# A change to a kernel

A Trainium2 kernel in Tile. Each change is traced through the code before it is run; then its result is given, and at the end why.

## The inputs

From the reference program:

~~~python
D_MODEL = 1024
BATCH = 1
SEQ = 512
DEPTH = 2
POOL_WINDOWS = (2, 4, 8, 16)
POOL_GROUP = 64
POOL_WIDTH = POOL_GROUP * len(POOL_WINDOWS)
ATTN_HEADS = 4
ATTN_HEAD_DIM = 64
ATTN_WIDTH = ATTN_HEADS * ATTN_HEAD_DIM
IDX_HEADS = 8
IDX_DIM = 64
TOPK_MAX = 256
Q_BLOCK = 128
HGRN_HEADS = 4
HGRN_EXPAND = 128
HGRN_HEAD_V = 128
HGRN_KW = HGRN_HEADS * HGRN_EXPAND
HGRN_VW = HGRN_HEADS * HGRN_HEAD_V
HGRN_CHUNK = 64
KEY_MAX = 1.0 - 1e-6
REL_BUCKETS = 32
REL_MAX_DIST = 128
D_FF = 2816
N_SUB = 3
DN_ALPHA = (2 * DEPTH) ** 0.25
DN_BETA = (8 * DEPTH) ** -0.25
LN_EPS = 1e-5
RMS_EPS = 1e-6
MIX_WIDTH = POOL_WIDTH + ATTN_WIDTH + HGRN_VW
MIX_IN_WIDTHS = (POOL_WIDTH, ATTN_WIDTH, ATTN_WIDTH, ATTN_WIDTH, IDX_HEADS * IDX_DIM, IDX_DIM, IDX_HEADS,
                 HGRN_KW, HGRN_KW, HGRN_VW, HGRN_VW, 3 * D_MODEL)
MIX_IN_WIDTH = sum(MIX_IN_WIDTHS)
MIX_SPLITS = tuple(int(s) for s in np.cumsum(MIX_IN_WIDTHS)[:-1])
kernel_name = 'hybrid_pool_dsa_hgrn2_block'
def setup_inputs(seed: int = 0) -> dict:
    key = jax.random.key(seed)
    ks = jax.random.split(key, 16)
    f32 = jnp.float32
    def n(k, shape):
        return jax.random.normal(k, shape, f32)
    x = n(ks[0], (BATCH, SEQ, D_MODEL))
    c = n(ks[1], (BATCH, D_MODEL))
    w_ada = n(ks[2], (DEPTH, D_MODEL, N_SUB * 3 * D_MODEL)) * (0.3 * D_MODEL ** -0.5)
    b_ada = 0.01 * n(ks[3], (DEPTH, N_SUB * 3 * D_MODEL))
    ln_g = 1.0 + 0.02 * n(ks[4], (DEPTH, N_SUB, D_MODEL))
    ln_b = 0.02 * n(ks[5], (DEPTH, N_SUB, D_MODEL))
    ffn_w_in = n(ks[6], (DEPTH, 2, D_MODEL, 2 * D_FF)) * D_MODEL ** -0.5
    ffn_w_out = n(ks[7], (DEPTH, 2, D_FF, D_MODEL)) * (DN_BETA * D_FF ** -0.5)
    mix_w_in = n(ks[8], (DEPTH, D_MODEL, MIX_IN_WIDTH)) * D_MODEL ** -0.5
    pool_w = n(ks[9], (DEPTH, len(POOL_WINDOWS), POOL_GROUP, POOL_GROUP)) * POOL_GROUP ** -0.5
    pool_scale = 1.0 + 0.02 * n(ks[10], (DEPTH, POOL_WIDTH))
    rel_bias = 0.5 * n(ks[11], (REL_BUCKETS, ATTN_HEADS))
    hgrn_lb = 1.0 + 0.1 * n(ks[12], (DEPTH, HGRN_KW))
    hgrn_norm_g = 1.0 + 0.02 * n(ks[13], (DEPTH, HGRN_VW))
    row_scale = jnp.concatenate([jnp.full((POOL_WIDTH,), POOL_WIDTH ** -0.5, f32),
                                 jnp.full((ATTN_WIDTH,), ATTN_WIDTH ** -0.5, f32),
                                 jnp.full((HGRN_VW,), HGRN_VW ** -0.5, f32)])
    w_branch = n(ks[14], (DEPTH, MIX_WIDTH, D_MODEL)) * row_scale[None, :, None]
    w_out = n(ks[15], (DEPTH, D_MODEL, D_MODEL)) * (DN_BETA * D_MODEL ** -0.5)
    return {'x': x, 'c': c, 'w_ada': w_ada, 'b_ada': b_ada, 'ln_g': ln_g, 'ln_b': ln_b,
            'ffn_w_in': ffn_w_in, 'ffn_w_out': ffn_w_out, 'mix_w_in': mix_w_in,
            'pool_w': pool_w, 'pool_scale': pool_scale, 'rel_bias': rel_bias,
            'hgrn_lb': hgrn_lb, 'hgrn_norm_g': hgrn_norm_g, 'w_branch': w_branch, 'w_out': w_out}
def setup_inputs(seed=0):
    import zlib
    import numpy as np
    out = dict(_drawn_inputs(seed))
    spreads = {}
    factors = {'b_ada': 5.652,
     'pool_scale': 8.0,
     'hgrn_lb': 8.0,
     'hgrn_norm_g': 28.593,
     'rel_bias': 3.987}
    for name, (base, spread) in spreads.items():
        noise = np.random.default_rng([zlib.crc32(name.encode()), seed]).standard_normal(out[name].shape)
        drawn = base * np.exp(spread * noise) if base else spread * noise
        out[name] = __import__('jax').numpy.asarray(drawn.astype(out[name].dtype))
    for name, factor in factors.items():
        out[name] = (out[name] * factor).astype(out[name].dtype)
    return out
~~~

## The kernel

This version passes the check below. Parts that the changes do not touch are left out, as marked.

~~~python
import math
from contextlib import ExitStack
import numpy as np
import concourse.bass as bass
import concourse.tile as tile
from concourse import mybir
from concourse._compat import with_exitstack
F32 = mybir.dt.float32
F32R = mybir.dt.float32r
U8 = mybir.dt.uint8
AF = mybir.ActivationFunctionType
ALU = mybir.AluOpType
AX = mybir.AxisListType
P = 128
D = 1024
T = 512
DEPTH = 2
DFF = 2816
KT = D // P
NTOK = T // P
NFF = DFF // P
NH = 4
IH = 8
SLOTS = 75
ALPHA = (2 * DEPTH) ** 0.25
LN_EPS = 1e-5
RMS_EPS = 1e-6
KEY_MAX = 1.0 - 1e-6
IDX_SCALE = (64 ** -0.5) * (8 ** -0.5)
TOPK = 128
HALVES = (slice(0, 64), slice(64, 128))
ADA_EVERY = 17000.0
NEG = -1e30
FAR = -3.0e38
MARK = -3.4e38
BW = 640
C_A, C_Q, C_V, C_QI, C_KI, C_HQ, C_HF, C_HI, C_HG, C_G = 0, 256, 768, 1024, 1536, 1608, 2120, 2632, 3144, 3656
K_ID, K_SUM, K_CM, K_RS, K_RC, K_IW, K_OH = 0, 128, 256, 768, 1280, 1312, 1314
K_MK = K_OH + BW
K_END = K_MK + P + 2 * 256
def shape_constants():
# ... lines 42 to 46 left out
    k[:, K_RS:K_RS + T] = (np.arange(T) % 8 != 0)[None, :]
    for g, w in enumerate((2, 4, 8, 16)):
        r = slice(64 * (g % 2), 64 * (g % 2) + 64)
        k[r, K_RC + 16 * (g // 2):K_RC + 16 * (g // 2) + 16] = 1.0 / np.minimum(np.arange(1, 17), w)
# ... lines 51 to 59 left out
    for n, w in enumerate((8, 16)):
        right = p[(p // w) % 2 == 1]
        lv = (p[:, None] // (2 * w) == right[None, :] // (2 * w)) & ((p[:, None] // w) % 2 == 0)
        m[:, P + 256 * n:P + 256 * (n + 1)] = np.tile(lv, (1, 4))
    return k
class Task:
    def __init__(self, gen, t):
        self.gen, self.t, self.want, self.done = gen, t, None, False
class Pace:
    SLACK = {"V": 2500.0, "S": 2500.0, "G": 4000.0}
    MARGIN = 700.0
    def __init__(self, tc):
        self.tc = tc
        self.clk = {"PE": 0.0, "V": 0.0, "S": 0.0, "G": 0.0}
        self.tasks, self.cur, self.free, self.ticks = [], None, 4, 0
    def cost(self, e, op, n, f32):
        if e == "PE":
            return 147.0 if op == "transpose" else (4.0 * n if f32 else max(n, 256)) / 2.4
        if e == "V":
            return 65.0 + n / (1.92 if op in ("tensor_scalar", "tensor_copy") else 0.96)
        if e == "S":
            return 190.0 + n / 1.4
        return 90.0 + n * (1.0 if op == "tensor_scalar" else 2.2)
    def op(self, e, name, aps, f32, ins):
        n = max(math.prod(a.shape[1:]) for a in aps)
        t0 = self.cur.t if self.cur else self.clk["PE"]
        end = max(self.clk[e], t0) + self.cost(e, name, n, f32)
        self.clk[e] = end
        if self.cur:
            self.cur.t = end + 100.0
            if e == "PE":
                self.tc.keep_in_program_order(ins)
    def spawn(self, gen, delay=0.0):
        task = Task(gen, self.clk["PE"] + delay)
        self.tasks.append(task)
        return task
    def ready(self, task):
        if task.want == "PE":
            return self.clk["PE"] >= task.t + self.MARGIN
        if task.want == "bank":
            return self.free > 0
        if task.want is None:
            return True
        if task.want == "tick":
            return self.ticks > task.seen
        if callable(task.want):
            return task.want()
        return self.clk[task.want] <= self.clk["PE"] + self.SLACK[task.want]
    def step(self, task):
        self.cur = task
        try:
            task.want, task.seen = next(task.gen), self.ticks
        except StopIteration:
            task.done = True
            self.tasks.remove(task)
        self.cur = None
    def tick(self):
        if self.cur is None:
            self.ticks += 1
            for task in list(self.tasks):
                while not task.done and self.ready(task):
                    self.step(task)
    def join(self, *tasks):
        while not all(t.done for t in tasks):
            self.tick()
            if not all(t.done for t in tasks):
                self.clk["PE"] += 200.0
class Paced:
    def __init__(self, pace, eng, name):
        self.pace, self.eng, self.name = pace, eng, name
    def __getattr__(self, op):
        f = getattr(self.eng, op)
        def call(*a, **k):
            ins = f(*a, **k)
            if op != "dma_start":
                out = [k["out"] if "out" in k else a[0]]
                if self.name != "PE":
                    out += [v for v in (*a, *k.values()) if hasattr(v, "shape")]
                self.pace.op(self.name, op, out, self.name == "PE" and a[1].dtype == F32, ins)
            return ins
        return call
@with_exitstack
def kernel_body(
# ... lines 143 to 146 left out
    w_ada: bass.AP,
    b_ada: bass.AP,
    ln_g: bass.AP,
    ln_b: bass.AP,
# ... lines 151 to 155 left out
    rel_bias: bass.AP,
    hgrn_lb: bass.AP,
    hgrn_norm_g: bass.AP,
    w_branch: bass.AP,
# ... lines 160 to 162 left out
):
    nc = tc.nc
    pace = Pace(tc)
    V, S, G, PE = (Paced(pace, e, n) for e, n in ((nc.vector, "V"), (nc.scalar, "S"), (nc.gpsimd, "G"), (nc.tensor, "PE")))
    cp = ctx.enter_context(tc.tile_pool(name="cp", bufs=1))
    wp = ctx.enter_context(tc.tile_pool(name="wp", bufs=SLOTS))
    rp = ctx.enter_context(tc.tile_pool(name="rp", bufs=2))
    hp = ctx.enter_context(tc.tile_pool(name="hp", bufs=3))
    sp = ctx.enter_context(tc.tile_pool(name="sp", bufs=8))
    mp = ctx.enter_context(tc.tile_pool(name="mp", bufs=2))
    pm = ctx.enter_context(tc.tile_pool(name="pm", bufs=4, space=bass.MemoryType.PSUM))
    pq = ctx.enter_context(tc.tile_pool(name="pq", bufs=4, space=bass.MemoryType.PSUM))
    dp = ctx.enter_context(tc.tile_pool(name="dp", bufs=1, space=bass.MemoryType.DRAM))
    def slot(name, dt=F32):
        return wp.tile([P, T], dt, name=name, tag="w")
    def bank(name):
        return pm.tile([P, 512], F32, name=name, tag="mm")
    def sbank(name):
        return pq.tile([P, 512], F32, name=name, tag="sm")
    def claim(name):
        while pace.free == 0:
            yield "bank"
        pace.free -= 1
        return sbank(name)
    def drop():
        pace.free += 1
    def small(w, name):
        return sp.tile([P, w], F32, name=name, tag="s%d" % w)
    kc = cp.tile([P, K_OH], F32, name="kc")
    nc.sync.dma_start(kc[:, 0:K_CM], consts[:, 0:K_CM])
    ident = kc[:, K_ID:K_ID + P]
    cm = kc[:, K_CM:K_CM + T]
    rs_mask = kc[:, K_RS:K_RS + T]
    mk = cp.tile([P, P + 512], U8, name="mk")
    mhalf = cp.tile([P, 4], F32, name="mhalf")
    V.memset(mhalf, -0.5)
    ones = cp.tile([P, 1], F32, name="ones")
    V.memset(ones, 1.0)
    def load_masks():
        nc.sync.dma_start(kc[:, K_CM:K_OH], consts[:, K_CM:K_OH])
        for o in (0, 320):
            mf = slot("mf")
            nc.sync.dma_start(mf[:, 0:320], consts[:, K_MK + o:K_MK + o + 320])
            G.tensor_copy(mk[:, o:o + 320], mf[:, 0:320])
    def rows_T(srcs, n, dst):
        r = slot("rows")
        o = 0
        for ap, m in srcs:
            nc.sync.dma_start(r[o:o + m, 0:P], ap)
            o += m
        def turn():
            ps = sbank("ps_rows")
            PE.transpose(ps[:, 0:n], r[0:n, 0:P], ident[0:n, 0:n])
            tc.keep_in_program_order(V.tensor_copy(dst, ps[:, 0:n]))
        return turn
    condT = cp.tile([P, 8], F32, name="condT")
    rows_T([(c.rearrange("o (r p) -> (o r) p", p=P), 8)], 8, condT)()
    S.activation(condT, condT, AF.Silu)
    badaT = cp.tile([P, 144], F32, name="badaT")
    parT = cp.tile([P, 20], F32, name="parT")
    psT, ngT, lbT = parT[:, 0:4], parT[:, 4:12], parT[:, 12:20]
    def early_params():
        turns = [rows_T([(b_ada[l:l + 1].rearrange("l (r p) -> (l r) p", p=P), 72)], 72, badaT[:, 72 * l:72 * l + 72])
                 for l in range(DEPTH)]
        turns.append(rows_T([(pool_scale.rearrange("l (r p) -> (l r) p", p=P), 4),
                (hgrn_norm_g.rearrange("l (r p) -> (l r) p", p=P), 8),
                (hgrn_lb.rearrange("l (r p) -> (l r) p", p=P), 8)], 20, parT))
        return turns
    modT = {}
    def load_raw(src, k, w, name):
        r = rp.tile([P, k, w], F32, name=name, tag="raw")
        nc.sync.dma_start(r, src.rearrange("(k p) c -> p k c", p=P))
        return r
    def ada_chunk(l, j, q, red):
        acc = slot("ada_acc")
        c0 = j * 3072 + q * 512
        raw = []
        def load():
            k = len(raw)
            if k < KT:
                raw.append(slot("ada_raw"))
                tc.keep_in_program_order(nc.sync.dma_start(raw[k], w_ada[l, k * P:k * P + P, c0:c0 + 512]))
        for k in range(3):
            load()
        t = pace.clk["PE"] + 3000.0
        yield lambda: pace.clk["PE"] >= t
        for k in range(KT):
            load()
            yield "V"
            if k == 0:
                V.tensor_scalar(acc, raw[k], condT[:, 0:1], None, op0=ALU.mult)
            else:
                V.scalar_tensor_tensor(acc, raw[k], condT[:, k:k + 1], acc, op0=ALU.mult, op1=ALU.add)
        tr = slot("ada_tr")
# ... lines 257 to 259 left out
    def ada_sum(l, j, q0, n, red):
        if (l, j) not in modT:
            modT[l, j] = mp.tile([P, 24], F32, name="modT", tag="modT", bufs=4)
# ... lines 263 to 268 left out
        for g in range(4):
            r = slice(32 * g, 32 * g + 32)
            V.tensor_tensor(modT[l, j][r, q0 * 4:(q0 + n) * 4], sums[r, g], badaT[r, o:o + 4 * n], op=ALU.add)
        drop()
    def gate_bc(l, j):
        g = small(8, "gt")
        V.tensor_scalar(g, modT[l, j][:, 16:24], 0.5, 0.5, op0=ALU.mult, op1=ALU.add)
        yield "PE"
        ps = yield from claim("ps_gt")
        PE.transpose(ps[0:8, 0:P], g, ident)
        row = mp.tile([8, P], F32, name="grow", tag="grow")
        S.activation(row, ps[0:8, 0:P], AF.Copy)
        drop()
        d = dp.tile([1, D], F32, name="gd_%d_%d" % (l, j))
        G.dma_start(d.rearrange("o (r p) -> (o r) p", p=P), row)
        gate_d[l, j] = d
    gate_d, ada_t, ada_at = {}, {}, [0.0]
    def ada(l, j, qs):
        red = mp.tile([P, 64], F32, name="red", tag="red")
        q0 = qs[0]
        for q in qs:
            yield lambda: pace.clk["PE"] >= ada_at[0]
            ada_at[0] = pace.clk["PE"] + ADA_EVERY
            yield from ada_chunk(l, j, q, red[:, (q - q0) * 16:(q - q0) * 16 + 16])
            if q in (3, 5):
                yield from ada_sum(l, j, q0, q + 1 - q0, red)
                q0 = 4
        yield from gate_bc(l, j)
    def bcast(row, name):
        res = []
        for h in range(2):
            b = slot(name)
            nc.sync.dma_start(b, row[:, h * 512:h * 512 + 512].broadcast_to([P, 512]))
            res.append(b)
        return res
    def split(src, shape):
        hi = hp.tile(shape, F32R, name="whi", tag="hi")
        lo = hp.tile(shape, F32R, name="wlo", tag="lo")
        S.activation(hi, src, AF.Copy)
        V.tensor_tensor(lo, src, hi.bitcast(F32), op=ALU.subtract)
        return hi, lo
    def split_slot(src, name):
        hi, lo = slot(name + "h", F32R), slot(name + "l", F32R)
        S.activation(hi, src, AF.Copy)
        V.tensor_tensor(lo, src, hi.bitcast(F32), op=ALU.subtract)
        return hi, lo
    def split_rows(src):
        return tuple(zip(*(split_slot(src[:, i], "wk") for i in range(2))))
    def row(w, i, cs):
        return w[i][:, cs] if isinstance(w, tuple) else w[:, i, cs]
    def mm3(ps, st, mv, first, last):
        (sh, sl), (mh, ml) = st, mv
        PE.matmul(ps, sh, mh, start=first, stop=False)
        PE.matmul(ps, sh, ml, start=False, stop=False)
        PE.matmul(ps, sl, mh, start=False, stop=last)
        pace.tick()
    def proj_T(wt, xs, ps, k0=0, nk=KT, tok=slice(0, T)):
        for k in range(k0, k0 + nk):
            mm3(ps, (wt[0][:, k], wt[1][:, k]), (xs[k][0][:, tok], xs[k][1][:, tok]), k == k0, k == k0 + nk - 1)
    def once(f):
        got = []
        def get():
            if not got:
                got.append(f())
            return got[0]
        return get
    def col_units(Wd, c0, n, fns, w=256, raw=None):
        for o in range(0, n, w):
            r = (lambda: raw) if raw is not None else once(lambda o=o: load_raw(Wd[:, c0 + o:c0 + o + min(w, n - o)], KT, min(w, n - o), "raw"))
            for u in range(0, min(w, n - o), P):
                cw = min(P, n - o - u)
                yield (lambda r=r, u=u, cw=cw: split(r()[:, :, u:u + cw], [P, KT, cw])), fns[(o + u) // P]
    def row_units(pairs, nk, Wd, n, w, consume, tail=4):
        for dh in range(n):
            ps, held = [], []
            for k0 in range(0, nk, 4):
                kn = min(4, nk - k0)
                r = once(lambda k0=k0, kn=kn, dh=dh: load_raw(Wd[k0 * P:(k0 + kn) * P, dh * w:dh * w + w], kn, w, "raw_d"))
                for o in range(0, kn, 2):
                    def mm(wt, kb=k0 + o, dh=dh, ps=ps, held=held):
                        if not ps:
                            ps += [bank("ps_d") for _ in range(NTOK)]
                        held.append((kb, wt))
                        if nk - tail <= kb < nk - 2:
                            return
                        for t in range(NTOK):
                            tt = slice(t * P, t * P + P)
                            for kb_, (hi, lo) in held:
                                for i in range(2):
                                    ah, al = pairs[kb_ + i]
                                    mm3(ps[t][:, 0:w], (ah[:, tt], al[:, tt]), (row(hi, i, slice(0, w)), row(lo, i, slice(0, w))), kb_ + i == 0, kb_ + i == nk - 1)
                            if kb == nk - 2:
                                consume(dh, t, ps[t])
                        held.clear()
                    kept = n > 1 and dh == n - 1 and k0 + o >= nk - tail
                    yield (lambda r=r, o=o, kept=kept: split_rows(r()[:, o:o + 2]) if kept else split(r()[:, o:o + 2], [P, 2, w])), mm
    xt = [[None, None] for _ in range(NTOK)]
    def load_x(q):
        for t in range(NTOK):
            if q % 2 == 0:
                xt[t][q // 2] = slot("x")
            c0 = q % 2 * 256
            tc.keep_in_program_order(nc.sync.dma_start(xt[t][q // 2][:, c0:c0 + 256], x[0, t * P:t * P + P, q * 256:q * 256 + 256]))
    modT[0, 0] = mp.tile([P, 24], F32, name="modT", tag="modT", bufs=4)
    gb0 = cp.tile([P, 8], F32, name="gb0")
    raw0 = {}
    def pairs0(a):
        return a.rearrange("p (n c) -> p n c", n=2)
    def load_first(q):
        for k in range(KT):
            raw0[q, k] = slot("ada0")
            tc.keep_in_program_order(nc.sync.dma_start(pairs0(raw0[q, k]),
                                                       pairs0(w_ada[0, k * P:k * P + P, 0:2 * D])[:, :, 256 * q:256 * q + 256]))
    def ada_first(q):
        pin = tc.keep_in_program_order
        acc = slot("ada_acc")
        def chain():
            for k in range(KT):
                pin(V.tensor_scalar(acc, raw0[q, k], condT[:, k:k + 1], None, op0=ALU.mult) if k == 0 else
                    V.scalar_tensor_tensor(acc, raw0[q, k], condT[:, k:k + 1], acc, op0=ALU.mult, op1=ALU.add))
        def finish():
            ps, mod = sbank("ps_ada"), modT[0, 0]
            for r in range(4):
                pin(PE.matmul(ps[:, r:r + 1], acc[:, r * P:r * P + P], ones, start=True, stop=True))
            pin(V.tensor_tensor(pairs0(mod[:, 0:16])[:, :, 2 * q:2 * q + 2], pairs0(ps[:, 0:4]),
                                pairs0(badaT[:, 0:16])[:, :, 2 * q:2 * q + 2], op=ALU.add))
            pin(V.tensor_scalar(gb0[:, 2 * q:2 * q + 2], mod[:, 8 + 2 * q:10 + 2 * q], 1.0, None, op0=ALU.add))
        return chain, finish
    load_first(0)
    param_turns = early_params()
    lnT = cp.tile([P, 96], F32, name="lnT")
    omlb = cp.tile([P, 8], F32, name="omlb")
    def late_params():
        load_masks()
        rows_T([(ln_g.rearrange("l j (r p) -> (l j r) p", p=P), 48), (ln_b.rearrange("l j (r p) -> (l j r) p", p=P), 48)], 96, lnT)()
        pin = tc.keep_in_program_order
        mx, e, sm = small(4, "lbm"), small(8, "lbe"), small(4, "lbs")
        pin(V.tensor_tensor(mx, lbT[:, 0:4], lbT[:, 4:8], op=ALU.max))
        for l in range(DEPTH):
            pin(V.tensor_tensor(e[:, 4 * l:4 * l + 4], lbT[:, 4 * l:4 * l + 4], mx, op=ALU.subtract))
        pin(S.activation(e, e, AF.Exp))
        pin(V.tensor_tensor(sm, e[:, 0:4], e[:, 4:8], op=ALU.add))
        pin(V.reciprocal(sm, sm))
        for l in range(DEPTH):
            pin(V.tensor_tensor(e[:, 4 * l:4 * l + 4], e[:, 4 * l:4 * l + 4], sm, op=ALU.mult))
        pin(V.tensor_tensor(sm, e[:, 0:4], e[:, 4:8], op=ALU.add))
        pin(V.tensor_tensor(omlb[:, 4:8], sm, e[:, 0:4], op=ALU.subtract))
        pin(V.tensor_tensor(omlb[:, 0:4], e[:, 0:4], e[:, 0:4], op=ALU.subtract))
        pin(V.tensor_scalar(omlb, omlb, -1.0, 1.0, op0=ALU.mult, op1=ALU.add))
    bias_r = dp.tile([NH, BW], F32, name="bias_r")
    bias_d = dp.tile([NH, P * BW], F32, name="bias_d")
    def make_bias():
        oh = [slot("oh"), slot("oh2")]
        nc.sync.dma_start(oh[0][0:32, :], consts[0:32, K_OH:K_OH + 512])
        nc.sync.dma_start(oh[1][0:32, 0:P], consts[0:32, K_OH + 512:K_OH + 640])
        rb = mp.tile([32, NH], F32, name="rb", tag="rb", bufs=1)
        nc.sync.dma_start(rb, rel_bias)
        pace.cur.t += 5000.0
        for n, (o, w) in enumerate(((0, 512), (512, 128))):
            yield "PE"
            ps = yield from claim("ps_rb")
            PE.matmul(ps[0:NH, 0:w], rb, oh[n][0:32, 0:w], start=True, stop=True)
            sb = slot("rbo")
            S.activation(sb[0:NH, 0:w], ps[0:NH, 0:w], AF.Copy)
            drop()
            nc.sync.dma_start(bias_r[:, o:o + w], sb[0:NH, 0:w])
        for h in range(NH):
            nc.sync.dma_start(bias_d[h].rearrange("(p f) -> p f", f=BW), bias_r[h:h + 1, :].broadcast_to([P, BW]))
    def prep_scales(l, j):
        gb = small(16, "gb")
        mod = modT[l, j]
        o = (l * 3 + j - 1) * 8
        V.scalar_tensor_tensor(gb[:, 0:8], mod[:, 8:16], 1.0, lnT[:, o:o + 8], op0=ALU.add, op1=ALU.mult)
        V.scalar_tensor_tensor(gb[:, 8:16], mod[:, 8:16], 1.0, lnT[:, 48 + o:56 + o], op0=ALU.add, op1=ALU.mult)
        V.tensor_tensor(gb[:, 8:16], gb[:, 8:16], mod[:, 0:8], op=ALU.add)
        return gb
    def prep_half(gb, xs, half, ks=range(KT)):
        for k2 in ks[::2]:
# ... lines 447 to 449 left out
            for k in (k2, k2 + 1):
                for t in range(2):
                    PE.transpose(ps[:, (k - k2) * 256 + t * P:(k - k2) * 256 + t * P + P],
                                 xt[2 * half + t][k // 4][:, (k % 4) * P:(k % 4) * P + P], ident)
            for k in (k2, k2 + 1):
                hm = mp.tile([P, 256], F32, name="hm", tag="hm", bufs=4)
                pv = ps[:, (k - k2) * 256:(k - k2) * 256 + 256]
                if k % 2:
                    S.activation(hm, pv, AF.Identity, scale=gb[:, k:k + 1], bias=gb[:, 8 + k:9 + k])
                else:
                    V.tensor_scalar(hm, pv, gb[:, k:k + 1], gb[:, 8 + k:9 + k], op0=ALU.mult, op1=ALU.add)
                hh, ll = (a[:, half * 256:half * 256 + 256] for a in xs[k])
                S.activation(hh, hm, AF.Copy)
                V.tensor_tensor(ll, hm, hh.bitcast(F32), op=ALU.subtract)
            drop()
            pace.cur.t = t0
    nxt = {}
    def begin_next(l, j, half):
        l, j = (l, j + 1) if j < 2 else (l + 1, 0)
        if l == DEPTH:
            return
        if half == 0:
            if (l, j) in ada_t:
                pace.join(ada_t[l, j])
            xs = [(slot("xh", F32R), slot("xl", F32R)) for _ in range(KT)]
            nxt[l, j] = [xs, prep_scales(l, j)]
        xs, gb = nxt[l, j][0:2]
        nxt[l, j].append(pace.spawn(prep_half(gb, xs, half), max(0.0, max(pace.clk["V"], pace.clk["G"]) - pace.clk["PE"])))
    def entry(l, j, xs, units, evict):
        ws, pss = [], []
        def first(wt, i):
            if i == 0:
                xs.extend(nxt[l, j][0])
                pace.join(nxt[l, j][2])
            ws.append(wt)
            pss.append(bank("ps_e"))
            m = wt[0].shape[2]
            proj_T(wt, xs, pss[i][0:m, 0:256], tok=slice(0, 256))
            if i == len(units) - 1:
                pace.join(nxt[l, j][3])
                for n, w in enumerate(ws):
                    m = w[0].shape[2]
                    proj_T(w, xs, pss[n][0:m, 256:512], tok=slice(256, 512))
                    evict(n, pss[n])
        for i, (sp_, _) in enumerate(units):
            yield sp_, (lambda wt, i=i: first(wt, i))
    def entry0(xs, Wd, raws, evict):
        pin = tc.keep_in_program_order
        rawx = [[slot("rawx").rearrange("p (k c) -> p k c", k=4) for _ in range(2)] for _ in range(2)]
        def load_w(q):
            rows = slice(256 * q, 256 * q + 256)
            for o, r in zip((0, DFF), raws):
                pin(nc.sync.dma_start(r[:, 2 * q:2 * q + 2], Wd[rows, o:o + 256].rearrange("(k p) c -> p k c", p=P)))
            for o, r in zip((256, DFF + 256), rawx):
                pin(nc.sync.dma_start(r[q // 2][:, q % 2 * 2:q % 2 * 2 + 2], Wd[rows, o:o + P].rearrange("(k p) c -> p k c", p=P)))
        load_x(0)
        load_w(0)
        for q in range(1, 4):
            load_first(q)
            load_x(q)
            load_w(q)
        pss = [bank("ps_e") for _ in range(4)] + [sbank("ps_e") for _ in range(2)]
        xs.extend((slot("xh", F32R), slot("xl", F32R)) for _ in range(KT))
        ws = []
        for n in range(3):
            ws.append([(a[:, 0:4], a[:, 4:8]) for a in (hp.tile([P, KT, P], F32R, name="w" + t, tag=t) for t in ("hi", "lo"))])
        for n in range(3):
            ws.append([[slot("we", F32R).rearrange("p (k c) -> p k c", k=4) for _ in range(2)] for _ in range(2)])
        steps = [ada_first(q) for q in range(4)]
        pxs = {}
        def transposed(k):
            pxs[k] = sbank("ps_x")
            for t in range(NTOK):
                pin(PE.transpose(pxs[k][:, t * P:t * P + P], xt[t][k // 4][:, (k % 4) * P:(k % 4) * P + P], ident))
        def modulated(q):
            for k in (2 * q, 2 * q + 1):
                a = slot("hm")
                pin(S.activation(a, pxs[k], AF.Identity, scale=gb0[:, k:k + 1], bias=modT[0, 0][:, k:k + 1]))
                pin(S.activation(xs[k][0], a, AF.Copy))
                pin(V.tensor_tensor(xs[k][1], a, xs[k][0].bitcast(F32), op=ALU.subtract))
        def weights(q):
            kr = slice(q % 2 * 2, q % 2 * 2 + 2)
            for n, (hi, lo) in enumerate(ws):
                src = raws[n % 2][:, 2 * q:2 * q + 2, n // 2 * P:n // 2 * P + P] if n < 4 else rawx[n % 2][q // 2][:, kr]
                pin(S.activation(hi[q // 2][:, kr], src, AF.Copy))
                pin(V.tensor_tensor(lo[q // 2][:, kr], src, hi[q // 2][:, kr].bitcast(F32), op=ALU.subtract))
        def products(k, ns):
            for n in ns:
                hi, lo = (a[k // 4][:, k % 4] for a in ws[n])
                for i, (a, b) in enumerate(((hi, xs[k][0]), (lo, xs[k][0]), (hi, xs[k][1]))):
                    pin(PE.matmul(pss[n], a, b, start=k == 0 and i == 0, stop=k == KT - 1 and i == 2))
        steps[0][0]()
        for turn in param_turns:
            turn()
        steps[0][1]()
        transposed(0)
        transposed(1)
        for q in range(4):
            modulated(q)
            weights(q)
            if q < 3:
                steps[q + 1][0]()
            products(2 * q, range(6))
            products(2 * q + 1, range(3))
            if q < 3:
                steps[q + 1][1]()
                transposed(2 * q + 2)
                transposed(2 * q + 3)
            products(2 * q + 1, range(3, 6))
        for n in range(6):
            evict(n, pss[n])
        late_params()
    def affine(l, j):
        l, j = (l, j - 1) if j else (l - 1, 2)
        if l < 0:
            return
        gr = bcast(ln_g[l, j:j + 1], "lng")
        br = bcast(ln_b[l, j:j + 1], "lnb")
        yield
        for h in range(2):
            for t in range(NTOK):
                for r, op in ((gr, ALU.mult), (br, ALU.add)):
                    tc.keep_in_program_order(V.tensor_tensor(xt[t][h], xt[t][h], r[h], op=op))
                yield
    def beside(units, gen):
        def go(mm):
            def f(wt):
                mm(wt)
                next(gen, None)
            return f
        for sp_, mm in units:
            yield sp_, go(mm)
    def finish(t, mv, rstd, gr, br):
        nb = small(1, "nb")
        V.scalar_tensor_tensor(nb, mv[:, 0:1], -1.0, rstd, op0=ALU.mult, op1=ALU.mult)
        a, b = xt[t]
        S.activation(b, b, AF.Identity, scale=rstd, bias=nb)
        e = V if t == NTOK - 1 else G
        e.tensor_tensor(b, b, gr[1], op=ALU.mult)
        V.scalar_tensor_tensor(a, a, mv[:, 0:1], gr[0], op0=ALU.subtract, op1=ALU.mult)
        V.scalar_tensor_tensor(a, a, rstd, br[0], op0=ALU.mult, op1=ALU.add)
        e.tensor_tensor(b, b, br[1], op=ALU.add)
        for h in range(2):
            nc.sync.dma_start(out[0, t * P:t * P + P, h * 512:h * 512 + 512], xt[t][h])
    def residual_norm(l, j):
        stats, gate, fin = {}, [], []
        final = l == DEPTH - 1 and j == 2
        def consume(dh, t, ps):
            if not gate:
                gate.extend(bcast(gate_d.pop((l, j)), "gate"))
            if t not in stats:
                stats[t] = mp.tile([P, 2, 6], F32, name="stats", tag="stats", bufs=4)
                if final and not fin:
                    fin.extend((bcast(ln_g[l, j:j + 1], "lng"), bcast(ln_b[l, j:j + 1], "lnb")))
            tmp = slot("tmp")
            V.tensor_tensor(tmp, ps, gate[dh], op=ALU.mult)
            V.scalar_tensor_tensor(xt[t][dh], xt[t][dh], ALPHA, tmp, op0=ALU.mult, op1=ALU.add)
            V.bn_stats(out=stats[t][:, dh, :], in_=xt[t][dh])
            if dh == 1:
                mv = small(2, "mv")
# ... lines 610 to 616 left out
                for h in range(2):
                    V.tensor_scalar(xt[t][h], xt[t][h], mv[:, 0:1], rstd, op0=ALU.subtract, op1=ALU.mult)
                if t % 2:
                    begin_next(l, j, t // 2)
        return consume
    def ffn(l, f, background):
        j = 2 * f
        xs, hT, gate_ps = [], [], {}
        W1, W2 = ffn_w_in[l, f], ffn_w_out[l, f]
        def evict(n, ps):
            if n == 0:
                background()
            if n % 2 == 0:
                gate_ps[n // 2] = ps
                return
            s = slot("s")
            S.activation(s, gate_ps.pop(n // 2), AF.Silu)
            V.tensor_tensor(s, s, ps, op=ALU.mult)
            hT.append(split_slot(s, "h"))
        def run(n):
            def mm(wt):
                ps = bank("ps_f")
                proj_T(wt, xs, ps)
                evict(n, ps)
            return mm
        units = []
        raws = (None, None) if l + j else [rp.tile([P, KT, 256], F32, name="raw", tag="raw") for _ in range(2)]
        for i in (range(0, NFF, 2) if l + j else range(3, NFF, 2)):
            m = min(2, NFF - i)
            g, u = (list(col_units(W1, o + i * P, m * P, [run(2 * (i + a) + b) for a in range(m)])) for b, o in enumerate((0, DFF)))
            units += [v for pair in zip(g, u) for v in pair]
        if l + j:
            yield from entry(l, j, xs, units[0:3], evict)
        else:
            entry0(xs, W1, raws, evict)
        yield from units[3 if l + j else 0:]
        yield from beside(row_units(hT, NFF, W2, 2, 512, residual_norm(l, j), 6), affine(l, j))
    def mixer(l):
        xs = []
        W = mix_w_in[l]
        st = {}
        kiT, qiT, qT, kT, iv, hq, ya, yb, yc = [], [], [], [], [], {}, [], [], []
        tasks = {}
        def run(fn):
            def mm(wt):
                ps = bank("ps_m")
                m = wt[0].shape[2]
                proj_T(wt, xs, ps[0:m])
                fn(ps)
            return mm
        def take_ki(ps):
            wi, kh, kl = slot("wi"), slot("kih", F32R), slot("kil", F32R)
            S.activation(wi[64:72], ps[64:72], AF.Copy)
            for r in HALVES:
                S.activation(kh[r], ps[0:64], AF.Copy)
            for r in HALVES:
                V.tensor_tensor(kl[r], ps[0:64], kh[0:64].bitcast(F32), op=ALU.subtract)
            kiT.extend((wi, kh, kl))
            st["wiN"] = mp.tile([P, NTOK, IH], F32, name="wiN", tag="wiN")
        def take_qi(ps):
            for o, r in enumerate(HALVES):
                q = slot("qiT", F32R)
                S.activation(q[r], ps[r], AF.Copy)
                V.tensor_tensor(q[HALVES[1 - o]], ps[r], q[r].bitcast(F32), op=ALU.subtract)
                qiT.append(q)
            if len(qiT) == IH:
                tasks["idx"] = pace.spawn(indexer(st, *kiT, qiT), 600.0)
        def take_qk(n, ps):
            if n < 2:
                for o, r in enumerate(HALVES):
                    q = slot("qT", F32R)
                    S.activation(q[r], ps[r], AF.Copy, scale=0.125)
                    V.scalar_tensor_tensor(q[HALVES[1 - o]], ps[r], 0.125, q[r].bitcast(F32), op0=ALU.mult, op1=ALU.subtract)
                    qT.append(q)
                return
            for r in HALVES:
                kh, kl = slot("kh", F32R), slot("kl", F32R)
                for r2 in HALVES:
                    S.activation(kh[r2], ps[r], AF.Copy)
                for r2 in HALVES:
                    V.tensor_tensor(kl[r2], ps[r], kh[r].bitcast(F32), op=ALU.subtract)
                kT.append((kh, kl))
            if n == 3:
                tasks["att"] = pace.spawn(attention(l, qT, kT, st, tasks["idx"], yb))
        def take_v(dh, t, ps):
            if t == 0:
                st["v"] = [slot("vN"), slot("vN2")]
            S.activation(st["v"][t // 2][:, (t % 2) * 256:(t % 2) * 256 + 256], ps[:, 0:256], AF.Copy)
        def take_i(dh, t, ps):
            v = slot("iv")
            S.activation(v, ps, AF.Copy)
            iv.append(v)
        def take_h(kind, h, ps):
            o = slot("hproj")
            S.activation(o, ps, AF.Sigmoid if kind == "f" else AF.Silu, scale=-1.0 if kind == "f" else 1.0)
            hq[kind, h] = o
            if kind == "f":
                tasks[h] = pace.spawn(hgrn_head(l, h, hq["q", h], o, hq["g", h], iv, yc), 600.0)
        def take_a(g2, ps):
            a = slot("a")
            S.activation(a, ps, AF.Copy)
            tasks["a", g2] = pace.spawn(pool_branch(l, g2, a, ya), 600.0)
        gates = {}
        def take_g(d, b, ps):
            g = slot("gate")
            S.activation(g, ps, AF.Tanh, scale=0.5)
            gates[d, b] = g
        merged, ys, aff = [], [], affine(l, 1)
        def branch(d):
            def mm(wt):
                if not ys:
                    pace.join(*tasks.values())
                    ys.extend(ya + yb + [y for _, y in sorted(yc, key=lambda y: y[0])])
                m = None
                for b, (k0, nk) in enumerate(((0, 2), (2, 2), (4, 4))):
                    ps = bank("ps_br")
                    proj_T(wt, ys, ps, k0=k0, nk=nk)
# ... lines 734 to 737 left out
                    m = g
                merged.append(split_slot(m, "mg"))
                next(aff)
            return mm
        def gate_units(i):
            for b in range(3):
                yield from col_units(W, C_G + b * D + i * 256, 256,
                                     [run(lambda ps, d=2 * i + o, b=b: take_g(d, b, ps)) for o in range(2)])
        first = list(col_units(W, C_KI, 72, [None])) + list(col_units(W, C_QI, 512, [run(take_qi)] * 4))
        yield from entry(l, 1, xs, first[0:3], lambda n, ps: take_ki(ps) if n == 0 else take_qi(ps))
        yield from first[3:]
        yield from row_units(xs, KT, W[:, C_HI:C_HI + 512], 1, 512, take_i)
        for h2 in range(2):
            for kind, base in (("q", C_HQ), ("g", C_HG), ("f", C_HF)):
                yield from col_units(W, base + h2 * 256, 256,
                                     [run(lambda ps, kind=kind, h=2 * h2 + o: take_h(kind, h, ps)) for o in range(2)])
        yield from col_units(W, C_A, 256, [run(lambda ps, g2=g2: take_a(g2, ps)) for g2 in range(2)])
        yield from row_units(xs, KT, W[:, C_V:C_V + 256], 1, 256, take_v)
        yield from col_units(W, C_Q, 512, [run(lambda ps, n=n: take_qk(n, ps)) for n in range(4)])
        yield from gate_units(0)
        yield from gate_units(1)
        for i in range(4):
            yield from col_units(w_branch[l], i * 256, 256, [branch(2 * i), branch(2 * i + 1)])
            if i + 2 < 4:
                yield from gate_units(i + 2)
        yield from beside(row_units(merged, KT, w_out[l], 2, 512, residual_norm(l, 1), 6), aff)
    def indexer(st, wi, kh, kl, qiT):
        t0 = pace.cur.t
# ... lines 766 to 773 left out
        for b in range(1, NTOK):
            w = (b + 1) * P
            sc = sel[b]
            for h in range(IH):
# ... lines 778 to 780 left out
                ps = yield from claim("ps_sc")
                for i, kk in enumerate((kh, kl)):
                    PE.matmul(ps[:, 0:w], qiT[h][:, b * P:b * P + P], kk[:, 0:w], start=i == 0, stop=i == 1)
                r = slot("relu")
                S.activation(r[:, 0:w], ps[:, 0:w], AF.Relu)
                drop()
                V.scalar_tensor_tensor(sc[:, 0:w], r[:, 0:w], st["wiN"][:, b, h:h + 1], cm[:, T - w:T] if h == 0 else sc[:, 0:w],
                                       op0=ALU.mult, op1=ALU.add)
        for r in range(TOPK // 8):
# ... lines 790 to 798 left out
    def hgrn_head(l, h, qf, sg, sgate, iv, yc):
        om = omlb[:, 4 * l + h:4 * l + h + 1]
        A = slot("lf")
        yield "V"
        V.tensor_scalar(A, sg, om, KEY_MAX, op0=ALU.mult, op1=ALU.min)
        S.activation(A, A, AF.Ln, scale=-1.0, bias=1.0)
# ... lines 805 to 807 left out
        V.tensor_tensor_scan(A, rs_mask, A, 0.0, op0=ALU.mult, op1=ALU.add)
# ... lines 809 to 812 left out
        S.activation(Ek, Eq, AF.Exp, scale=-1.0)
        S.activation(Eq, Eq, AF.Exp)
        yield "V"
        V.tensor_tensor(Eq, Eq, qf, op=ALU.mult)
        V.tensor_tensor(Ek, Ek, key, op=ALU.mult)
# ... lines 818 to 830 left out
        def halves(a, m):
            return a.rearrange("p (b two m) -> p b two m", two=2, m=m)
# ... lines 833 to 898 left out
        on = slot("on")
# ... lines 900 to 910 left out
    def pool_branch(l, g2, a, ya):
# ... lines 912 to 927 left out
        pw = mp.tile([P, P], F32, name="pw", tag="pw")
# ... lines 929 to 934 left out
        PE.matmul(pp, pw, d, start=True, stop=True)
        y = slot("yap")
        S.activation(y, pp, AF.Copy, scale=psT[:, 2 * l + g2:2 * l + g2 + 1])
# ... lines 938 to 1000 left out
                def chain():
                    if l == 0:
                        yield from ada(0, 0, (4, 5))
                        yield from make_bias()
                    yield from ada(l, 1, range(6))
                ada_t[l, 1] = pace.spawn(chain())
                def after():
                    yield lambda: ada_t[l, 1].done
                    yield from ada(l, 2, range(6))
# ... lines 1010 to 1013 left out
    def trunk():
        for l in range(DEPTH):
            yield from ffn(l, 0, background(l, 0))
            yield from mixer(l)
            yield from ffn(l, 1, background(l, 1))
    held = None
# ... lines 1020 to 1023 left out
        held = (wt, mm)
    held[1](held[0])
_INS = ['x', 'c', 'w_ada', 'b_ada', 'ln_g', 'ln_b', 'ffn_w_in', 'ffn_w_out', 'mix_w_in', 'pool_w', 'pool_scale',
        'rel_bias', 'hgrn_lb', 'hgrn_norm_g', 'w_branch', 'w_out']
_OUTS = [((1, 512, 1024), 'float32')]
def kernel(**inputs):
# ... lines 1030 to 1036 left out
    for name, a in arrays.items():
        args.append(nc.dram_tensor(name, a.shape, mybir.dt.from_np(a.dtype), kind="ExternalInput").ap())
    for i, (shape, dtype) in enumerate(_OUTS):
        dt = mybir.dt.from_np(np.dtype(dtype))
        args.append(nc.dram_tensor(f"out_{i}_dram", shape, dt, kind="ExternalOutput").ap())
# ... lines 1042 to 1047 left out
~~~

## The check

Each version is built for the chip and then run in the instruction-level simulator with its race detector on. The run must end, and the outputs must be finite and agree with the reference within bounds. A version can fail by a data race, a semaphore race, a deadlock, NaN or inf, wrong values, a read of memory that it has not written, or a refusal by the build. The simulator fills memory that was never written with NaN and refuses most reads of bytes that still belong to an earlier tile. Tile gives a tile its slot at its first write; tiles of one tag take their slots in the order in which the code first writes them, while other ready work may be reordered; a deadlock over slots is found when the kernel is built.

## Change 1, to the kernel above

~~~diff
--- before.py
+++ after.py
@@ -204,11 +204,11 @@
             mf = slot("mf")
             nc.sync.dma_start(mf[:, 0:320], consts[:, K_MK + o:K_MK + o + 320])
             G.tensor_copy(mk[:, o:o + 320], mf[:, 0:320])
-    def rows_T(srcs, n, dst):
+    def rows_T(srcs, n, dst, queue=nc.sync):
         r = slot("rows")
         o = 0
         for ap, m in srcs:
-            nc.sync.dma_start(r[o:o + m, 0:P], ap)
+            queue.dma_start(r[o:o + m, 0:P], ap)
             o += m
         def turn():
             ps = sbank("ps_rows")
@@ -222,11 +222,11 @@
     parT = cp.tile([P, 20], F32, name="parT")
     psT, ngT, lbT = parT[:, 0:4], parT[:, 4:12], parT[:, 12:20]
     def early_params():
-        turns = [rows_T([(b_ada[l:l + 1].rearrange("l (r p) -> (l r) p", p=P), 72)], 72, badaT[:, 72 * l:72 * l + 72])
+        turns = [rows_T([(b_ada[l:l + 1].rearrange("l (r p) -> (l r) p", p=P), 72)], 72, badaT[:, 72 * l:72 * l + 72], nc.gpsimd)
                  for l in range(DEPTH)]
         turns.append(rows_T([(pool_scale.rearrange("l (r p) -> (l r) p", p=P), 4),
                 (hgrn_norm_g.rearrange("l (r p) -> (l r) p", p=P), 8),
-                (hgrn_lb.rearrange("l (r p) -> (l r) p", p=P), 8)], 20, parT))
+                (hgrn_lb.rearrange("l (r p) -> (l r) p", p=P), 8)], 20, parT, nc.gpsimd))
         return turns
     modT = {}
     def load_raw(src, k, w, name):
@@ -363,12 +363,12 @@
                     kept = n > 1 and dh == n - 1 and k0 + o >= nk - tail
                     yield (lambda r=r, o=o, kept=kept: split_rows(r()[:, o:o + 2]) if kept else split(r()[:, o:o + 2], [P, 2, w])), mm
     xt = [[None, None] for _ in range(NTOK)]
-    def load_x(q):
+    def load_x(q, queue=nc.sync):
         for t in range(NTOK):
             if q % 2 == 0:
                 xt[t][q // 2] = slot("x")
             c0 = q % 2 * 256
-            tc.keep_in_program_order(nc.sync.dma_start(xt[t][q // 2][:, c0:c0 + 256], x[0, t * P:t * P + P, q * 256:q * 256 + 256]))
+            tc.keep_in_program_order(queue.dma_start(xt[t][q // 2][:, c0:c0 + 256], x[0, t * P:t * P + P, q * 256:q * 256 + 256]))
     modT[0, 0] = mp.tile([P, 24], F32, name="modT", tag="modT", bufs=4)
     gb0 = cp.tile([P, 8], F32, name="gb0")
     raw0 = {}
@@ -394,13 +394,14 @@
                                 pairs0(badaT[:, 0:16])[:, :, 2 * q:2 * q + 2], op=ALU.add))
             pin(V.tensor_scalar(gb0[:, 2 * q:2 * q + 2], mod[:, 8 + 2 * q:10 + 2 * q], 1.0, None, op0=ALU.add))
         return chain, finish
+    param_turns = early_params()
     load_first(0)
-    param_turns = early_params()
     lnT = cp.tile([P, 96], F32, name="lnT")
     omlb = cp.tile([P, 8], F32, name="omlb")
     def late_params():
         load_masks()
         rows_T([(ln_g.rearrange("l j (r p) -> (l j r) p", p=P), 48), (ln_b.rearrange("l j (r p) -> (l j r) p", p=P), 48)], 96, lnT)()
+    def lower_bounds():
         pin = tc.keep_in_program_order
         mx, e, sm = small(4, "lbm"), small(8, "lbe"), small(4, "lbs")
         pin(V.tensor_tensor(mx, lbT[:, 0:4], lbT[:, 4:8], op=ALU.max))
@@ -496,14 +497,14 @@
     def entry0(xs, Wd, raws, evict):
         pin = tc.keep_in_program_order
         rawx = [[slot("rawx").rearrange("p (k c) -> p k c", k=4) for _ in range(2)] for _ in range(2)]
-        def load_w(q):
+        def load_w(q, queue=nc.sync):
             rows = slice(256 * q, 256 * q + 256)
             for o, r in zip((0, DFF), raws):
-                pin(nc.sync.dma_start(r[:, 2 * q:2 * q + 2], Wd[rows, o:o + 256].rearrange("(k p) c -> p k c", p=P)))
+                pin(queue.dma_start(r[:, 2 * q:2 * q + 2], Wd[rows, o:o + 256].rearrange("(k p) c -> p k c", p=P)))
             for o, r in zip((256, DFF + 256), rawx):
-                pin(nc.sync.dma_start(r[q // 2][:, q % 2 * 2:q % 2 * 2 + 2], Wd[rows, o:o + P].rearrange("(k p) c -> p k c", p=P)))
-        load_x(0)
-        load_w(0)
+                pin(queue.dma_start(r[q // 2][:, q % 2 * 2:q % 2 * 2 + 2], Wd[rows, o:o + P].rearrange("(k p) c -> p k c", p=P)))
+        load_x(0, nc.scalar)
+        load_w(0, nc.scalar)
         for q in range(1, 4):
             load_first(q)
             load_x(q)
@@ -522,46 +523,58 @@
             for t in range(NTOK):
                 pin(PE.transpose(pxs[k][:, t * P:t * P + P], xt[t][k // 4][:, (k % 4) * P:(k % 4) * P + P], ident))
         def modulated(q):
-            for k in (2 * q, 2 * q + 1):
+            lows = [lambda lo=lo, src=src, hi=hi: pin(V.tensor_tensor(lo, src, hi.bitcast(F32), op=ALU.subtract)) for hi, lo, src in parts[q]]
+            for f in lows[0:3]:
+                f()
+            for i, k in enumerate((2 * q, 2 * q + 1)):
                 a = slot("hm")
                 pin(S.activation(a, pxs[k], AF.Identity, scale=gb0[:, k:k + 1], bias=modT[0, 0][:, k:k + 1]))
                 pin(S.activation(xs[k][0], a, AF.Copy))
                 pin(V.tensor_tensor(xs[k][1], a, xs[k][0].bitcast(F32), op=ALU.subtract))
+                if i == 0:
+                    for f in lows[3:]:
+                        f()
+        parts = {}
         def weights(q):
             kr = slice(q % 2 * 2, q % 2 * 2 + 2)
+            parts[q] = []
             for n, (hi, lo) in enumerate(ws):
                 src = raws[n % 2][:, 2 * q:2 * q + 2, n // 2 * P:n // 2 * P + P] if n < 4 else rawx[n % 2][q // 2][:, kr]
-                pin(S.activation(hi[q // 2][:, kr], src, AF.Copy))
-                pin(V.tensor_tensor(lo[q // 2][:, kr], src, hi[q // 2][:, kr].bitcast(F32), op=ALU.subtract))
+                h, l = hi[q // 2][:, kr], lo[q // 2][:, kr]
+                pin(S.activation(h, src, AF.Copy))
+                parts[q].append((h, l, src))
         def products(k, ns):
-            for n in ns:
-                hi, lo = (a[k // 4][:, k % 4] for a in ws[n])
-                for i, (a, b) in enumerate(((hi, xs[k][0]), (lo, xs[k][0]), (hi, xs[k][1]))):
-                    pin(PE.matmul(pss[n], a, b, start=k == 0 and i == 0, stop=k == KT - 1 and i == 2))
+            for j in range(3):
+                for n in ns:
+                    hi, lo = (a[k // 4][:, k % 4] for a in ws[n])
+                    a, b = ((hi, xs[k][0]), (lo, xs[k][0]), (hi, xs[k][1]))[j]
+                    pin(PE.matmul(pss[n], a, b, start=k == 0 and j == 0, stop=k == KT - 1 and j == 2))
         steps[0][0]()
         for turn in param_turns:
             turn()
-        steps[0][1]()
         transposed(0)
         transposed(1)
+        steps[0][1]()
+        weights(0)
         for q in range(4):
             modulated(q)
-            weights(q)
             if q < 3:
+                weights(q + 1)
                 steps[q + 1][0]()
             products(2 * q, range(6))
-            products(2 * q + 1, range(3))
+            products(2 * q + 1, range(4 if q < 3 else 6))
             if q < 3:
-                steps[q + 1][1]()
                 transposed(2 * q + 2)
                 transposed(2 * q + 3)
-            products(2 * q + 1, range(3, 6))
+                steps[q + 1][1]()
+                products(2 * q + 1, range(4, 6))
         for n in range(6):
             evict(n, pss[n])
         late_params()
     def affine(l, j):
         l, j = (l, j - 1) if j else (l - 1, 2)
         if l < 0:
+            lower_bounds()
             return
         gr = bcast(ln_g[l, j:j + 1], "lng")
         br = bcast(ln_b[l, j:j + 1], "lnb")
~~~

### Trace

1. The diff, in order.
 - `rows_T` gains `queue=nc.sync`. The three `early_params` calls pass `nc.gpsimd`, still into `slot("rows")` tiles (tag "w").
 - `load_x` gains a queue argument, as does `load_w`. Their q=0 calls use `nc.scalar`.
 - `early_params()` moves ahead of `load_first(0)`, so the order of tag "w" slots changes.
 - `late_params` is cut in two. `lower_bounds` (tags s4, s8; reads `lbT`, writes `omlb`) is now called from `affine` when `l < 0`.
 - `modulated` now emits the low-part subtractions from `parts[q]`. `weights` only emits the ScalarE copies and records the triples.
 - `products` loops j outside n.
 - In the main sequence of `entry0`, `steps[0][1]()` comes after the two `transposed` calls and `weights` runs one q ahead. `steps[q + 1][1]()` now comes after both `transposed(2 * q + 2)` and `transposed(2 * q + 3)`. The split of `products` changes from 3+3 to 4+2. PSUM tag "sm" is touched.

2. The queues. `nc.gpsimd` and `nc.scalar` both issue plain DMAs, and all of these are fp32 to fp32 with no transpose. The Trainium skill's DMA page allows plain copies from SP, ACT and GpSimd alike, all on the same 16 engines. The row pieces of 4, 8 and 8 rows go to disjoint rows 0:4, 4:12 and 12:20, and `turn` reads `r[0:n]` with n=20, so every row that is read has been written. Could the new queues drop an order? Tile tracks the tile accesses and waits on each DMA's completion, so the consumer still waits. Legal and closed.

3. Slot order of tag "w". Three "rows" slots now precede the eight "ada0" slots. All are DMA destinations whose readers come later in the code, and 75 slots are available. Before, the same tiles were held over the same period. No extra tiles are created here.

4. `lower_bounds`. Does anything call it? `affine` contains `yield`, so its body runs only at the first `next`. `ffn(0, 0)` passes `affine(0, 0)` to `beside`, whose `f` does `next(gen, None)` after the first row unit's `mm`. Inside, j=0 gives (l, j) = (-1, 2), so `lower_bounds()` runs once and the generator returns; later calls of `next` get None. In the mixer, `affine(l, 1)` maps to (l, 0), so there is no second call. `omlb` is read in `hgrn_head` at `om = omlb[:, 4 * l + h:...]`, spawned only from `take_h` in the mixer, which follows the whole ffn(0,0). `lbT` is part of `parT`, written by the third `param_turns` entry. `lower_bounds` is a closure defined before use, and its names `small`, `lbT`, `omlb` exist. Closed.

5. The split weights. For q=0, `weights(0)` precedes the loop and fills `parts[0]` with 6 triples; `modulated(0)` emits lows 0..2, then for i=0 the k=0 work, then lows 3..5, then the k=1 work. `weights(1)` follows and fills `parts[1]` before `modulated(1)`. For q=3, `weights(3)` was issued at q=2, and no `weights(4)` is called because of `if q < 3`. The lambdas bind `lo`, `src`, `hi` by default arguments, so no late binding occurs. `parts` is defined below `modulated` but assigned before it is called. Each `lo` is therefore written before `products(2 * q, ...)`.

6. `products`. For k=0, bank n receives hi·xh with start=True at j=0, then lo·xh, then hi·xl. Each n has its own bank, so one bank's start does not clear another's bits; on the Trainium skill's PSUM page, `first_mm` clears only the bank holding the output. For k=7, stop comes at j=2. The split covers n = 0..3 and then 4, 5 for q<3, and all six at q=3. Every product is emitted exactly once.

7. Tag "sm". The pool is `pq`, `bufs=4`, and each `sbank` tile is [128, 512] fp32, one full bank. Users in `entry0`: `pss[4]` and `pss[5]` (`[sbank("ps_e") for _ in range(2)]`), the `ps_x` tiles of `transposed`, and `ps_ada` in `finish`. Slots are taken at first write, so the order of first writes matters. The start runs as follows.
 - The `ps_rows` tiles are copied out and released.
 - x0 and x1 are written (2 held), then ada0 (3 held), which is freed once `V.tensor_tensor` has read it.
 - `modulated(0)` reads x0 and x1, which frees them.
 - `products(0, range(6))` first writes pss[4] and pss[5]. They stay held until `evict(n, pss[n])` after the whole loop. Held: 2.

8. First trip, q=0, continued. `products(1, range(4))` takes no new "sm" tile. `transposed(2)` takes x2 (3 held). `transposed(3)` takes x3 (4 held). Then `steps[1][1]()` runs `sbank("ps_ada")` and its first matmul needs a fifth slot. Can any of the four be free by then?
 - pss[4] and pss[5] still await k=1 through k=7 and the evict, and `products(1, range(4, 6))` comes after `steps[1][1]()`.
 - x2 and x3 are read only by `modulated(1)`: `S.activation(a, pxs[k], AF.Identity, scale=gb0[:, k:k + 1], bias=modT[0, 0][:, k:k + 1])` with k=2, 3.
 - `gb0[:, 2:4]` and those columns of `modT[0, 0]` are written by this very `finish`, from `ps_ada`.

 So ada1 waits for a release of x2 or x3, that release waits for `modulated(1)`, and `modulated(1)` waits for ada1.

9. Could reordering break the cycle? The transposes and the ada matmuls are all pinned by `keep_in_program_order`, and tiles of one tag are first written in code order, so ada1 cannot take a slot ahead of x2 or x3. The other pool, `pm`, is a separate tag whose 4 banks hold pss[0..3]. The old order had ada1 before x2 and x3: held pss[4], pss[5], ada1, x2, with x3 taking ada1's slot once VectorE had read it, which needs nothing from x2. That explains why four slots sufficed before.

10. Weighing. Steps 2 to 6 close. Step 8 leaves a circular wait over the four "sm" banks on the first trip, certain on every schedule, and met at build time during slot allocation, before any value is computed. The left-out lines are not needed: every tile in the cycle is in printed lines. The forecast is a deadlock.

Verdict before the run: it deadlocks (chance of passing: 3 in 100).

### Result

The version deadlocked.

~~~text
DeadlockException: Deadlock detected!
Tile pw_13933 (needed by I-13934, InstMemset from kernel.py::133) is waiting for a slot of tag 'pw' (without tag= or offset=, a tile's tag is its name) of pool 'mp' (bufs=2); all of that tag's slots are held by pw_4693, pw_4870.
Tile raw_632 (needed by I-633, InstDMACopy from kernel.py::234) is waiting for a slot of tag 'raw' (without tag= or offset=, a tile's tag is its name) of pool 'rp' (bufs=2); all of that tag's slots are held by raw_127, raw_128.
Tile ps_ada_373 (needed by I-374, InstMatmult from kernel.py::133) is waiting for a slot of tag 'sm' of pool 'pq' (bufs=4); all of that tag's slots are held by ps_e_225, ps_e_226, ps_x_363, ps_x_368.
If the tiles on a line above must be live at the same time, raise bufs= for their tag or give some of them another tag.
  line 1055, in kernel: with tile.TileContext(nc) as tc:
~~~

## Trying a fix

Step 8 found this fault. On the line for tag 'sm', ps_e_225 and ps_e_226 are pss[4] and pss[5], ps_x_363 and ps_x_368 are x2 and x3, and ps_ada_373 is the fifth tile, requested by `steps[q + 1][1]()`. The lines for 'pw' and 'raw' name work farther on.

~~~diff
--- before.py
+++ after.py
@@ -566,6 +566,6 @@
             if q < 3:
                 transposed(2 * q + 2)
+                steps[q + 1][1]()
                 transposed(2 * q + 3)
-                steps[q + 1][1]()
                 products(2 * q + 1, range(4, 6))
         for n in range(6):
~~~

Before x3, tag 'sm' holds pss[4], pss[5], x2 and ada1: four banks. The `V.tensor_tensor` in `finish` reads ada1 and needs nothing from x3, so x3 can take that bank; `modulated(q + 1)` then frees x2 and x3 for the next trip. The raw tiles follow once `entry0` ends. Slot order of tag 'w', the new queues and the later `lower_bounds` have not yet been exercised past this deadlock, but recounting shows no cycle or missing write. Chance of passing: 90 in 100.

The patched version passed the check.

The run confirms that the swap ends the deadlock, and that the queue, split-weight and `lower_bounds` edits pass with it; the patched version was not run on a chip. It cures the fault and gives up only the transposes of x3 ahead of the ada matmuls: x3 now waits for VectorE to read `ps_ada`. "The raw tiles follow once `entry0` ends" is off: their last reads are in `modulated(3)`. The order before the loop needs no mending.

## Why change 1 failed

The deciding rule comes from the check: tiles of one tag are first written in code order, so a tile whose release needs a later tile of its own tag must leave a slot for that one. Before the change `steps[q + 1][1]()` preceded both transposes, and VectorE's read of `ps_ada` gave its bank back without waiting on x2 or x3. One transposed tile ahead of it still fits, two do not.

On a chip. The build stops while the instructions are being ordered, so no program exists and nothing reaches a chip.

The trace in hindsight. The forecast was right. Step 8 decided it, and step 9 named what protected the original order. The result confirms that the stop comes at build time. The checks of steps 2 to 6 found nothing against the change, and the patched version keeps those edits and passes, which agrees with them. No second fault showed, and the cycle rested on no left-out line.

To carry over. When a change moves a producer behind the tiles that its result will release, count the slots of their shared tag at its first write, with long-held accumulators included. Do it at the first trip where those accumulators are already written, since the same order before the loop held only three of four.
